# A change to a kernel

A Trainium2 kernel in Tile. Each change is traced through the code before it is run; then its result is given, and at the end why.

## The inputs

From the reference program:

~~~python
D_MODEL = 1024
BATCH = 1
SEQ = 512
DEPTH = 2
GRID_W = 64
CTX_LEN = 256
N_MIXERS = 4
MIX_CONV = 0
MIX_POOL = 1
MIX_MLA = 2
MIX_CHUNK = 3
BRANCH = D_MODEL
EPS = 1e-6
CONV_WIDTH = 31
POOL_WINDOWS = (2, 4, 8, 16)
POOL_GROUP = BRANCH // len(POOL_WINDOWS)
MLA_HEADS = D_MODEL // 128
MLA_NOPE = 128
MLA_ROPE = 64
MLA_V = 128
MLA_Q_RANK = 3 * D_MODEL // 8
MLA_KV_RANK = D_MODEL // 4
MLA_KVC = MLA_KV_RANK + MLA_ROPE
MLA_SCALE = (MLA_NOPE + MLA_ROPE) ** -0.5
ROPE_THETA = 10000.0
Q_BLOCK = 128
CHUNK = 128
CHUNK_GROUPS = 8
CHUNK_GC = BRANCH // CHUNK_GROUPS
DEPTH_2 = 1
SB_HEADS = 16
SB_HEAD_DIM = 64
SB_WIDTH = SB_HEADS * SB_HEAD_DIM
RET_HEADS = 4
RET_QK_DIM = 256
RET_V_DIM = 2 * RET_QK_DIM
RET_QK_WIDTH = RET_HEADS * RET_QK_DIM
RET_V_WIDTH = RET_HEADS * RET_V_DIM
N_BRANCH = 2
BLOCK = 128
D_FF = -(-8 * D_MODEL // (3 * 256)) * 256
ROPE_BASE = 10000.0
N_MOD = 6
IN_WIDTH = 3 * SB_WIDTH + 2 * RET_QK_WIDTH + 2 * RET_V_WIDTH + N_BRANCH * D_MODEL
def setup_inputs(seed=0):
    out = dict(first_inputs(seed))
    for name, value in second_inputs(seed + 1).items():
        if name != "x":
            out[name + "_2"] = value
    return out
def setup_inputs(seed=0):
    import zlib
    import numpy as np
    out = dict(_drawn_inputs(seed))
    spreads = {}
    factors = {'norm_g': 3.2,
     'b_mod': 5.792,
     'cv_db': 8.0,
     'cv_ln_g': 7.122,
     'cv_ln_b': 8.0,
     'pl_scale': 5.311,
     'g_norm1_2': 13.561,
     'b_branch_2': 62.926,
     'g_norm2_2': 13.07,
     'g_final_2': 8.145}
    for name, (base, spread) in spreads.items():
        noise = np.random.default_rng([zlib.crc32(name.encode()), seed]).standard_normal(out[name].shape)
        drawn = base * np.exp(spread * noise) if base else spread * noise
        out[name] = jnp.asarray(drawn.astype(out[name].dtype))
    for name, factor in factors.items():
        out[name] = (out[name] * factor).astype(out[name].dtype)
    return out
~~~

## The kernel

This version passes the check below. Parts that the changes do not touch are left out, as marked.

~~~python
import re
from contextlib import ExitStack
import numpy as np
import concourse.bass as bass
from concourse import mybir
from concourse._compat import with_exitstack
F32 = mybir.dt.float32
F32R = mybir.dt.float32r
AF = mybir.ActivationFunctionType
ALU = mybir.AluOpType
P = 128
T = 512
D = 1024
KC = D // P
DFF = 2816
NF = DFF // P
TAPS = 31
HALO = TAPS // 2
EPS = 1e-6
WINDOWS = (2, 4, 8, 16)
RET_HEADS = 4
BIG = -float(2.0 ** 100)
WIDE = T + 2 * 16
GB = 8
VEC = {}
# ... lines 26 to 33 left out
NVEC, NHEAD = _n, VEC["dw"]
def of(name, pairs):
    return [(name, k, m) for k, m in pairs]
def blocks_m_major(ms, ks):
    return [(k, m) for m in ms for k in ks]
def blocks_k_major(ms, ks):
    return [(k, m) for k in ks for m in ms]
HAND = {getattr(mybir.EngineType, e) for e in ("Activation", "Pool", "DVE", "PE")}
ON_DVE, ON_POOL, ON_PE = (0, 2), (1,), (3, 4, 5, 6, 7)
PLAN = (
    "v g p g l12 e g e p e l4 e p e v g bGG x12 v p e v e bAG v e v bGG e v2 g p2 g c3G p e g e g l13 bVG bVG p l5 "
    "e p bVG p v e bVG v2 x13 e p l6 bVG e l14 e bGV p bGG v e bGG v bGG p g v e p e c4V e bGG x14 l7 v bVV e g p "
    "bGG e bGG g p l15 v e2 v p g bAG x15 bGV g e l16 bVG v p2 e bAG p g p2 bGG p e v bGG e c5V l17 v2 p g x16 bVA "
    "e v x17 e bAG e v2 e bAG v bGG v bVG l18 p2 v e2 bGV e v x18 p e bAG c6V v bVG e p v2 p bGV p l19 bAG e2 c0V e "
    "g c7V x19 c2G l20 c1V l21 s x20 s g l22 x22 s g x21 z0V z1G g l23 y0GAV x23 z2G z3G y1GAV m y3GAV z5G y2GVV "
    "z7G z6G y5GAG m z4V g m y4GVV g m y7GAV m g y6VVG g m m g"
).split()
WAIT = {"v": 1, "q": 1, "k": 1, "min": 2, "max": 1, "split": 2, "exp": 3, "out": 0}
START = "FFSFFFSFFF"
STEP = "WOSFFF"
ON = {"sp": "VVV", "aa": "AVA"}
K8 = range(KC)
CV_FIRST = [0, 8, 1, 9, 2, 10, 3, 11]
CV_REST = [int(t[1:]) for t in PLAN if t[0] == "l"]
TAIL = blocks_k_major(range(6), K8) + blocks_m_major((6, 7), K8)
GRP = [(k, 2 * g + m) for g in range(4) for m in range(2) for k in (2 * g, 2 * g + 1)]
SBQ, SBK, SBV, RQ, RK, RV, RG, BRS, BRR = 0, 8, 16, 24, 32, 40, 56, 72, 80
def wide(base, n=4):
    return [(k, base + i) for k in K8 for i in range(n)]
SB_ORDER = "q0 k0 q1 k1 v0 q2 k2 q3 k3 v1 q4 k4 q5 k5 v2 q6 k6 q7 k7 v3".split()
def in2(name, i):
    if name == "v":
        return wide(SBV + 2 * i, 2)
    if name in "qk":
        return blocks_m_major(((SBQ if name == "q" else SBK) + i,), K8)
    if name == "rqk":
        return blocks_m_major((RQ + 2 * i, RQ + 2 * i + 1, RK + 2 * i, RK + 2 * i + 1), K8)
    if name == "rv":
        return wide(RV + 4 * i)
    if name == "rg":
        return blocks_m_major(range(RG + 4 * i, RG + 4 * i + 4), K8)
    return blocks_m_major(range(BRS, BRS + 16), K8)
BLOCKS = of("cv_w_in", blocks_k_major(CV_FIRST, K8) + blocks_m_major(CV_REST, K8)) + of("cv_w_out", TAIL)
BLOCKS += of("pl_w_in", blocks_m_major(range(16), K8)) + of("pl_w_grp", GRP) + of("pl_w_out", TAIL)
for _w in SB_ORDER:
    BLOCKS += of("w_in_2", in2(_w[0], int(_w[1:])))
for _h in range(RET_HEADS):
    if _h == 0:
        BLOCKS += of("w_in_2", in2("rqk", 0) + in2("rg", 0) + in2("rv", 0))
        BLOCKS += of("w_proj_sb_2", blocks_m_major(K8, K8))
    else:
        BLOCKS += of("w_in_2", in2("rv", _h) + in2("rg", _h))
    BLOCKS += of("w_in_2", in2("rqk", _h + 1) if _h + 1 < RET_HEADS else in2("br", 0))
    BLOCKS += of("w_proj_ret_2", blocks_m_major(K8, range(4 * _h, 4 * _h + 4)))
BLOCKS += of("w_out_2", TAIL)
for _i in range(NF):
    BLOCKS += of("w_ffn_in_2", blocks_m_major((_i, NF + _i), K8))
BLOCKS += of("w_ffn_out_2", blocks_m_major(range(8), range(NF)))
LEAD = 2
CROSS = {1: (4, 0, 3, 1, 5, 3, 4), 2: (4, 2, 5, 2, 7, 4, 2), 3: (4, 0, 3, 1, 5, 3, 2)}
@with_exitstack
def body(ctx: ExitStack, tc, ap, out):
    nc = tc.nc
    PS = bass.MemoryType.PSUM
    const = ctx.enter_context(tc.tile_pool(name="const", bufs=1))
    wst = ctx.enter_context(tc.tile_pool(name="wst", bufs=3))
    gst = ctx.enter_context(tc.tile_pool(name="gst", bufs=2))
    wsp = ctx.enter_context(tc.tile_pool(name="wsp", bufs=3))
    hp = ctx.enter_context(tc.tile_pool(name="hp", bufs=16))
    tiny = ctx.enter_context(tc.tile_pool(name="tiny", bufs=4))
    psm = ctx.enter_context(tc.tile_pool(name="psm", bufs=2, space=PS))
    psr = ctx.enter_context(tc.tile_pool(name="psr", bufs=2, space=PS))
    uid = [0]
    def nm(p):
        uid[0] += 1
        return f"{p}{uid[0]}"
    class Phase:
        def __init__(self, name, bufs):
            self.stack, self.name = ExitStack(), name
            self.pool = {}
            for t, n in bufs.items():
                kw = {"space": PS} if t in "zd" else {}
                n = n[0] if isinstance(n, tuple) else n
                self.pool[t] = self.stack.enter_context(tc.tile_pool(name=f"{name}_{t}", bufs=n, reuse_waits="tile", **kw))
        def close(self):
            self.stack.close()
    phase = [Phase("A", {"y": 4, "e": 14, "p": 2, "dg": 6, "v": 2, "c": 10, "a": 20, "z": 2, "d": 2})]
    def at(tag="a", dt=F32, n=T):
        return phase[0].pool[tag].tile([P, n], dt, tag=tag, name=nm(tag))
    def ht():
        return hp.tile([P, T], F32R, tag="h", name=nm("h"))
    def pm():
        return psm.tile([P, T], F32, tag="m", name=nm("m"))
    def pz():
        return at("z")
    def pd():
        return at("d")
    def pr():
        return psr.tile([P, T], F32, tag="r", name=nm("r"))
    def f(x):
        return x.bitcast(F32)
    mm = nc.tensor.matmul
    V, A, G = nc.vector, nc.scalar, nc.gpsimd
    HALF = (slice(0, 64), slice(64, 128))
    vec = const.tile([P, NVEC], F32, name="vec")
    crow = gst.tile([P, D], F32, tag="g", name="crow")[0:1, :]
    ident = const.tile([P, P], F32, name="ident")
    x = []
    with tc.high_priority(offset=20000):
        for k in range(KC):
            t = const.tile([P, T], F32, name=nm("x"))
            nc.sync.dma_start(out=t, in_=ap["xt"][k])
            x.append(t)
            if k == 0:
                nc.sync.dma_start(out=crow, in_=ap["c"])
        nc.sync.dma_start(out=vec[:, 0:NHEAD], in_=ap["vec"][:, 0:NHEAD])
        nc.sync.dma_start(out=ident, in_=ap["cst"][:, 0:P])
    def vc(name, i, n=1):
        return vec[:, VEC[name] + i:VEC[name] + i + n]
    def silu_c(name):
        t = const.tile([P, D], F32, tag="cb", name=nm("cb"))
        nc.sync.dma_start(out=t, in_=ap[name].broadcast_to((P, D)))
        A.activation(out=t, in_=t, func=AF.Silu)
        return t
    cb = []
    cstr = const.tile([P, 4 * P], F32R, name="cstr")
    identr, tri, upper, mask = (cstr[:, i * P:(i + 1) * P] for i in range(4))
    ones1 = const.tile([P, 1], F32, name="ones1")
    V.memset(ones1, 1.0)
    avg = const.tile([P, P], F32, name="avg")
    V.memset(avg, 1.0 / P)
    halfn = const.tile([P, 4], F32, name="halfn")
    V.memset(halfn, -0.5)
    mod = const.tile([P, 96], F32, name="mod")
    b1 = const.tile([P, 32], F32, name="b1")
    def bias_of(j):
        if j < 24:
            return b1[:, j - 8:j - 7] if 8 <= j < 16 else vc("b_mod0", j)
        if j < 48:
            j -= 24
            return b1[:, j:j + 1] if 8 <= j < 16 else vc("b_mod1", j)
        j -= 48
        if 8 <= j < 16:
            return b1[:, j + 8:j + 9]
        if 32 <= j < 40:
            return b1[:, j - 8:j - 7]
        return vc("b_ada", j)
    done, pace = [0], [0]
    def gemv():
        i = done[0]
        if i >= 96:
            return
        done[0] += 1
        if i == 48:
            cb.append(silu_c("c_2"))
        j = MOD_ORDER[i]
        with tc.high_priority(offset=3000):
            t = gst.tile([P, D], F32, tag="g", name=nm("gw"))
            nc.sync.dma_start(out=t, in_=ap["wmod"][j])
        product = V.tensor_tensor_reduce(
            out=t, in0=t, in1=cb[-1], scale=1.0, scalar=bias_of(j),
            op0=ALU.mult, op1=ALU.add, accum_out=mod[:, j:j + 1])
        tc.keep_in_program_order(product)
    def need(n):
        while done[0] < n:
            gemv()
    at_block, loaded, fetched, groups, lead, ahead = [0], [0], [], {}, [LEAD], [0]
    def fetch(n):
        while len(fetched) <= min(n, len(BLOCKS) // GB - 1):
            w = wst.tile([P, GB * P], F32, tag="w", name=nm("w"))
            with tc.high_priority(offset=3000):
                nc.sync.dma_start(out=w, in_=ap["weights"][len(fetched)])
            fetched.append(w)
    def group(g, engs=None):
        for _ in group_steps(g, engs):
            pass
        return groups[g]
    def group_steps(g, engs=None):
        while loaded[0] <= min(max(g, min(g + lead[0], at_block[0] // GB + 2)), len(BLOCKS) // GB - 1):
            n = loaded[0]
            loaded[0] += 1
            for _ in range(pace[0]):
                gemv()
            fetch(n + ahead[0])
            w, fetched[n] = fetched[n], None
            hi = wsp.tile([P, GB * P], F32R, tag="hi", name=nm("whi"))
            lo = wsp.tile([P, GB * P], F32R, tag="lo", name=nm("wlo"))
            A.copy(out=hi, in_=w)
            yield
            es = engs or (V if n else G,)
            for e, i in zip(es, range(0, GB * P, GB * P // len(es))):
                part = slice(i, i + GB * P // len(es))
                e.tensor_tensor(out=lo[:, part], in0=w[:, part], in1=f(hi[:, part]), op=ALU.subtract)
            groups[n] = hi, lo
            del w
    def block(i, n=1):
        g, r = divmod(at_block[0] + i, GB)
        hi, lo = group(g)
        return hi[:, r * P:(r + n) * P], lo[:, r * P:(r + n) * P]
    def mm3(o, l, r, first, last):
        mm(o, l[0], r[0], start=first, stop=False)
        mm(o, l[0], r[1], start=False, stop=False)
        mm(o, l[1], r[0], start=False, stop=last)
    def cols(hl, a, b):
        return hl[0][:, a:b], hl[1][:, a:b]
    turn = [0]
    def acc():
        turn[0] += 1
        return pm() if turn[0] % 2 else pz()
    def lin(src, ms, kn, evac, halves=False, acc=acc):
        if not halves:
            for m in ms:
                o = acc()
                for k in range(kn):
                    mm3(o, block(0), src[k], k == 0, k == kn - 1)
                    at_block[0] += 1
                evac(m, o, 0, T)
            return
        for a in (0, T // 2):
            b = a + T // 2
            for i, m in enumerate(ms):
                o = acc()
                for k in range(kn):
                    mm3(o[:, a:b], block(i * kn + k), cols(src[k], a, b), k == 0, k == kn - 1)
                evac(m, o, a, b)
        at_block[0] += len(ms) * kn
    def lin_k_steps(src, ms, kn, evac, banks=None):
        for k in range(kn):
            hi, lo = src(k) if callable(src) else src[k]
            ws = [block(i) for i in range(len(ms))]
            if k == 0:
                of = banks or (pm, pm, pz, pz, pd, pd, pr, pr)
                os = [of[i]() for i in range(len(ms))]
            if k == kn - 1:
                for o, w in zip(os, ws):
                    mm3(o, w, (hi, lo), False, True)
            else:
                for o, w in zip(os, ws):
                    mm(o, w[0], hi, start=k == 0, stop=False)
                    mm(o, w[1], hi, start=False, stop=False)
                for o, w in zip(os, ws):
                    mm(o, w[0], lo, start=False, stop=False)
            at_block[0] += len(ms)
            yield
        for i, m in enumerate(ms):
            evac(m, os[i], 0, T)
    def lin_k(*args):
        for _ in lin_k_steps(*args):
            pass
    def split(src, scale=None, into=None, tag="a"):
        hi, lo = into or (at(tag, F32R), at(tag, F32R))
        if scale is None:
            A.copy(out=hi, in_=src)
            V.tensor_sub(out=lo, in0=src, in1=f(hi))
        else:
            A.mul(out=hi, in_=src, mul=scale)
            V.scalar_tensor_tensor(out=lo, in0=src, scalar=scale, in1=f(hi), op0=ALU.mult, op1=ALU.subtract)
        return hi, lo
    def split_in(t, a=0, b=T, into=None, eng=None, n=T, tag="a"):
        hi, lo = into or (at(tag, F32R, n), at(tag, F32R, n))
        V.tensor_copy(out=hi[:, a:b], in_=t[:, a:b])
        (eng or V).tensor_tensor(out=lo[:, a:b], in0=t[:, a:b], in1=f(hi[:, a:b]), op=ALU.subtract)
        return hi, lo
    class Stat:
        def __init__(self, eng):
            self.n, self.acc, self.eng = 0, None, eng
        def add(self, t):
            self.n += 1
            if self.n == 1:
                self.acc = t
                return
            n = self.acc
            self.eng.tensor_tensor(out=n, in0=self.acc, in1=t, op=ALU.add)
    def colsum(ps, c0, tiles, a, b, first=True, last=True):
        for i, t in enumerate(tiles):
            for j in range(a // P, b // P):
                start = first and i == 0 and j == a // P
                mm(ps[:, c0 + j:c0 + j + 1], t[:, j * P:(j + 1) * P], ones1, start=start, stop=last and i == len(tiles) - 1, skip_group_check=True)
    def bcast(ps, r, a, b):
        for j in range(a // P, b // P):
            mm(ps[:, j * P:(j + 1) * P], r[:, j:j + 1].to_broadcast([P, P]), ident, start=True, stop=True)
    def rsqrt_steps(c, sq, n, a, b, rb, begun=False):
        j0, j1 = a // P, b // P
        colsum(c, 0, sq, a, b, not begun)
        yield
        v = tiny.tile([P, 4], F32, tag="v", name=nm("v"))
        V.tensor_scalar(out=v[:, j0:j1], in0=c[:, j0:j1], scalar1=1.0 / n, scalar2=EPS, op0=ALU.mult, op1=ALU.add)
        r = tiny.tile([P, 4], F32, tag="r", name=nm("r"))
        G.tensor_tensor(out=r[:, j0:j1], in0=v[:, j0:j1], in1=halfn[:, j0:j1], op=ALU.pow)
        yield
        bcast(rb, r, a, b)
    class Norm:
        def __init__(self, gcol, shcol, tag, eng=G, n=6):
            self.g, self.sh, self.tag = gcol, shcol, tag
            self.sum, self.n = Stat(eng), n
            self.late, self.tail = [], {}
            self.h = {}
        def chunk(self, m, a, b):
            if m < self.n:
                t = at(self.tag)
                A.activation(out=t, in_=x[m], func=AF.Square)
                if m >= 3 and self.n == 6:
                    self.late.append(t)
                else:
                    self.sum.add(t)
                return
            if m not in self.tail:
                self.tail[m] = at(self.tag)
            A.activation(out=self.tail[m][:, a:b], in_=x[m][:, a:b], func=AF.Square)
        def sum_half(self, m, a, b):
            V.tensor_tensor(out=self.sum.acc[:, a:b], in0=self.sum.acc[:, a:b], in1=self.tail[m][:, a:b], op=ALU.add)
        def sum_late(self):
            for t in self.late[1:] + [self.sum.acc]:
                V.tensor_tensor(out=self.late[0], in0=self.late[0], in1=t, op=ALU.add)
            self.sum.acc = self.late[0]
        def steps(self, a, b, early=False):
            if a == 0:
                self.sums, self.rb = pr(), pr()
            if early:
                colsum(self.sums, 0, [self.sum.acc], a, b, last=False)
                yield
            yield from rsqrt_steps(self.sums, [self.sum.acc] * (not early) + [self.tail[KC - 1]], D, a, b, self.rb, early)
        def stat(self, a, b):
            for _ in self.steps(a, b):
                pass
        def make_steps(self, k, a, b, pool=False):
# ... lines 360 to 363 left out
            V.scalar_tensor_tensor(out=t, in0=x[k][:, a:b], scalar=self.g(k), in1=self.rb[:, a:b], op0=ALU.mult, op1=ALU.mult)
            A.activation(out=hi[:, a:b], in_=t, func=AF.Identity, bias=self.sh(k))
            if pool:
                A.activation(out=t, in_=t, func=AF.Identity, bias=self.sh(k))
            yield
            if pool:
# ... lines 370 to 372 left out
        def make(self, *args):
            for _ in self.make_steps(*args):
                pass
        def makes(self, a, b):
            last = iter(())
            for k in range(KC):
                work = self.make_steps(k, a, b, k % 2)
                next(work)
                next(last, 0)
                last = work
                yield
            next(last, 0)
            yield
    geff = const.tile([P, 32], F32, name="geff")
    def make_geff(i, gname, sccol, k0=0, n=8):
        V.tensor_tensor(out=geff[:, 8 * i + k0:8 * i + k0 + n], in0=vc(gname, k0, n), in1=mod[:, sccol + k0:sccol + k0 + n], op=ALU.mult)
    NE = 64 * len(ON_PE)
    dwr, dwl = at("a", F32R, NE), at("a", F32, NE)
    dws = f(dwr), dwl
    diag = const.tile([P, P // 2], F32, name="diag")
    def taps():
        A.copy(out=dwr, in_=vc("dwe", 0, NE))
        V.tensor_sub(out=dwl, in0=vc("dwe", 0, NE), in1=f(dwr))
        V.tensor_tensor(out=diag, in0=ident[:, 0:P // 2], in1=ident[:, P // 2:P], op=ALU.add)
# ... lines 397 to 426 left out
    WY = T + 2 * HALO
    H2 = T // 2
    WE = H2 + 16
# ... lines 430 to 433 left out
    def tap(i, j):
        c = VEC["dw"] + i * TAPS + j
        return vec[:, c:c + 1]
    def conv_vector(chunks):
        ys = [ytile.pop(i) for i in chunks]
        for i in chunks:
            cv[i] = at("d")
        for j in range(TAPS):
            for y, i in zip(ys, chunks):
                if j == 0:
                    V.tensor_scalar(out=cv[i], in0=y[:, 0:T], scalar1=tap(i, 0), scalar2=vc("db", i), op0=ALU.mult, op1=ALU.add)
                else:
                    V.scalar_tensor_tensor(out=cv[i], in0=y[:, j:j + T], scalar=tap(i, j), in1=cv[i], op0=ALU.mult, op1=ALU.add)
            yield
    def conv_pool(i):
        y, o = ytile.pop(i), at("v")
        A.activation(out=o, in_=y[:, 0:T], func=AF.Identity, scale=tap(i, 0), bias=vc("db", i))
        for j in range(1, TAPS):
            p = at("p")
            A.mul(out=p, in_=y[:, j:j + T], mul=tap(i, j))
            G.tensor_tensor(out=o, in0=o, in1=p, op=ALU.add)
            if j == TAPS - 1:
                cv[i] = o
            yield
    def conv_tensor(i):
        ys, o = ytile.pop(i), pz()
        for g in range(2):
            for n in range(4):
                dg = early.pop(0)
                for j in range(4):
                    q = 15 - 4 * n - j
                    r = ys[g][0][:, q:q + H2], ys[g][1][:, q:q + H2]
                    mm3(o[:, g * H2:(g + 1) * H2], cols(dg, j * P, j * P + P), r, q == 15 and g == 0, q == 0 and g == 1)
                if g == 1 and n == 3:
                    cv[i] = o
                yield
    def conv_end(i, eng):
        v = cv.pop(i)
        if not shift:
            c = v
            if i not in ON_POOL:
                c = at("c")
                A.copy(out=c, in_=v)
            m = pr()
            mm(m, avg, c, start=True, stop=True)
            s = at("a")
# ... lines 480 to 492 left out
        q = at("v" if to_sum else "c")
        A.activation(out=q, in_=t, func=AF.Square)
        if not to_sum:
            to_sum.extend((t, q))
# ... lines 497 to 503 left out
    def ev_in(m, o, a, b):
# ... lines 505 to 507 left out
        if m < 16:
            i = m - 8
            s = at()
            A.activation(out=s, in_=o, func=AF.Sigmoid)
            v = pending.pop(i)
            if i in ON_PE:
# ... lines 514 to 528 left out
        t = at()
        A.activation(out=t, in_=o, func=AF.Silu)
        pending[m] = t
    def chain(make, chunks):
        for i in chunks:
            yield from make(i)
    def layer_stats():
        st = pr()
        colsum(st, 0, to_sum[:1], 0, T)
        colsum(st, 4, to_sum[1:], 0, T)
        yield
        mean = tiny.tile([P, 4], F32, tag="v", name=nm("mean"))
        V.tensor_scalar(out=mean, in0=st[:, 0:4], scalar1=1.0 / D, scalar2=None, op0=ALU.mult)
        msq = tiny.tile([P, 4], F32, tag="v2", name=nm("msq"))
        V.tensor_tensor(out=msq, in0=mean, in1=mean, op=ALU.mult)
        var = tiny.tile([P, 4], F32, tag="v3", name=nm("var"))
        V.scalar_tensor_tensor(out=var, in0=st[:, 4:8], scalar=1.0 / D, in1=msq, op0=ALU.mult, op1=ALU.subtract)
        V.tensor_scalar(out=var, in0=var, scalar1=EPS, scalar2=None, op0=ALU.add)
        rl = tiny.tile([P, 4], F32, tag="r", name=nm("rl"))
        G.tensor_tensor(out=rl, in0=var, in1=halfn, op=ALU.pow)
        mr = tiny.tile([P, 4], F32, tag="r2", name=nm("mr"))
        V.scalar_tensor_tensor(out=mr, in0=mean, scalar=-1.0, in1=rl, op0=ALU.mult, op1=ALU.mult)
        yield
        ln.extend((pr(), pr()))
        bcast(ln[0], rl, 0, T)
        bcast(ln[1], mr, 0, T)
        ln.append(at("c"))
        A.copy(out=ln[2], in_=ln[0])
# ... lines 557 to 559 left out
    def z_norm(k, eng):
        rb, mb, rs = ln
        t = yc[k]
        eng.tensor_tensor(out=t, in0=t, in1=rb if eng is V else rs, op=ALU.mult)
        V.tensor_tensor(out=t, in0=t, in1=mb, op=ALU.add)
        A.activation(out=t, in_=t, func=AF.Silu, scale=vc("ln_g", k), bias=vc("ln_b", k))
    def z_gate(k, eng, eng_hi, eng_lo):
        t = yc.pop(k)
        eng.tensor_tensor(out=t, in0=t, in1=pending.pop(16 + k), op=ALU.mult)
        hi, lo = zs[k] = at("a", F32R), at("a", F32R)
        if eng_hi is A:
            A.copy(out=hi, in_=t)
        else:
            V.tensor_copy(out=hi, in_=t)
        eng_lo.tensor_tensor(out=lo, in0=t, in1=f(hi), op=ALU.subtract)
    def residual(gate, norm):
        def ev(m, o, a, b):
            V.scalar_tensor_tensor(out=x[m][:, a:b], in0=o[:, a:b], scalar=gate(m), in1=x[m][:, a:b], op0=ALU.mult, op1=ALU.add)
            norm.chunk(m, a, b)
        return ev
    def crossing(which, src, ev, norm, half, free, *tiles):
        (a0, b0), (a1, b1) = LEFT, RIGHT = (0, T // 2), (T // 2, T)
        left, right = norm.steps(*LEFT), norm.steps(*RIGHT)
        makes = norm.makes(*LEFT), norm.makes(*RIGHT)
        def part(i, o, src, a, b, ks=range(KC)):
            for k in ks:
                mm3(o[:, a:b], block(i * KC + k), cols(src[k], a, b), k == 0, k == KC - 1)
        sum_left, cast_left, first_makes, sum_right, cast_right, *lags = CROSS[which]
        lead[0], g = 0, at_block[0] // GB
        o = half()
        part(0, o, src, *LEFT)
        ev(6, o, *LEFT)
        o = half()
        part(1, o, src, *LEFT)
        norm.sum_late()
        ev(7, o, *LEFT)
        norm.sum_half(6, *LEFT)
        o = free()
        part(0, o, src, *RIGHT, range(sum_left))
        next(left)
        next(left)
        group(g + 2)
        part(0, o, src, *RIGHT, range(sum_left, KC))
        ev(6, o, *RIGHT)
        norm.sum_half(6, *RIGHT)
        at_block[0] += KC
        weights = group_steps(g + 3, (V, G))
        next(weights)
        o = free()
        part(0, o, src, *RIGHT, range(cast_left))
        next(left, 0)
        part(0, o, src, *RIGHT, range(cast_left, KC))
        at_block[0] += KC
        for k in range(first_makes):
            next(makes[0])
            if k == 1:
                next(weights, 0)
        ev(7, o, *RIGHT)
        res = [of() for of in tiles]
        n = len(res)
        def his(a, b, i, k):
            o, w, t = res[i][:, a:b], block(i * KC + k), norm.h[k][0][:, a:b]
            mm(o, w[0], t, start=k == 0, stop=False)
            mm(o, w[1], t, start=False, stop=False)
        def los(a, b, i, k):
            mm(res[i][:, a:b], block(i * KC + k)[0], norm.h[k][1][:, a:b], start=False, stop=k == KC - 1)
        for half, lag in zip((LEFT, RIGHT), lags):
            for step in range(KC + lag * n):
                if half is LEFT:
                    next(makes[0], 0)
                for i in range(n):
                    k = step - lag * i
                    if 0 <= k < KC:
                        his(*half, i, k)
                    if 0 <= k - lag < KC:
                        los(*half, i, k - lag)
                if half is LEFT and step == sum_right:
                    next(right)
                    next(right)
                if half is LEFT and step == cast_right:
                    next(right, 0)
                    group(g + 4, (V, G))
                    for _ in makes[1]:
                        pass
        at_block[0] += n * KC
        lead[0] = LEAD
        turn[0] = 1
        return res
    running = {"p": chain(conv_pool, ON_POOL), "e": chain(conv_tensor, ON_PE), "v": conv_vector(ON_DVE)}
    with tc.manual_schedule(engines=HAND):
        n0 = Norm(lambda k: geff[:, k:k + 1], lambda k: mod[:, k:k + 1], "c")
        A.preload_act_table_set("silu_and_others")
        cb.append(const.tile([P, D], F32, tag="cb", name=nm("cb")))
        os = [at("z"), at("d")]
        for i, o in enumerate(os):
            mm(o, ones1[0:1, :].to_broadcast([1, P]), crow[:, i * T:(i + 1) * T], start=True, stop=True)
        sq = Stat(V)
        for k in range(KC):
            t = at("c")
            A.activation(out=t, in_=x[k], func=AF.Square)
            sq.add(t)
            if k in (5, 6):
                A.activation(out=cb[0][:, (k - 5) * T:(k - 4) * T], in_=os[k - 5], func=AF.Silu)
        n0.rb = pr()
        def first():
            for i, (name, c) in enumerate((("b_mod0", 8), ("b_mod1", 8), ("b_ada", 8), ("b_ada", 32))):
                V.tensor_scalar(out=b1[:, 8 * i:8 * i + 8], in0=vc(name, c, 8), scalar1=1.0, scalar2=None, op0=ALU.add)
            need(1)
            yield
            need(2)
            make_geff(0, "norm_g0", 8, 0, 1)
            block(0)
            with tc.high_priority(offset=3000):
                nc.sync.dma_start(out=vec[:, NHEAD:], in_=ap["vec"][:, NHEAD:])
            yield
        lead[0] = 0
        work = first()
        for _ in rsqrt_steps(pr(), [sq.acc], D, 0, T, n0.rb):
            next(work)
        lead[0] = 1
        lin_k(h0, CV_FIRST, KC, ev_in)
        lead[0], ahead[0] = LEAD, 1
        engine = {"V": V, "A": A, "G": G}
        raw, zs = {}, [None] * KC
        n1 = Norm(lambda k: geff[:, 8 + k:9 + k], lambda k: mod[:, 24 + k:25 + k], "c")
        ev_out = residual(lambda m: mod[:, 16 + m:17 + m], n1)
        products = lin_k_steps(lambda k: zs[k], range(6), KC, ev_out)
        for act in PLAN:
            kind, n, on = re.fullmatch(r"([a-z])(\d*)([A-Z]*)", act).groups()
            n = int(n or 1)
            if kind == "l":
                lin(n0.h, (n,), KC, lambda m, o, a, b: raw.update({m: o}), acc=pm)
            if kind == "x" or kind == "l" and n < 8:
                ev_in(n, raw.pop(n), 0, T)
            elif kind in running:
                for _ in range(n):
                    next(running[kind], 0)
            elif kind == "b":
                for _ in range(n):
                    early.append(diagonals(*later.pop(0), [engine[e] for e in on]))
            elif kind == "g":
                need(done[0] + n)
            elif kind == "c":
                conv_end(n, engine[on])
            elif kind == "s":
                next(stats)
            elif kind == "z":
                z_norm(n, engine[on])
            elif kind == "y":
                z_gate(n, *[engine[e] for e in on])
            elif kind == "m":
                next(products)
        need(40)
        make_geff(1, "norm_g1", 32)
        for _ in products:
            pass
        first = crossing(1, zs, ev_out, n1, pr, pz, pm, pm, pz)
    cst = at()
    nc.sync.dma_start(out=cst, in_=ap["cst"])
    V.tensor_copy(out=cstr, in_=cst)
    cnt = []
    for i in range(4):
        t = at("v" if i < 2 else "p")
        nc.scalar.dma_start(out=t, in_=ap["cnt"][i])
        cnt.append(t)
    pooled, sg = {}, {}
    def pool_chunk(m, v):
        w = WINDOWS[m // 2]
        W = T + 16
        cur, n = v, 1
        while n < w:
            s = at("y", F32, W)
            G.tensor_tensor(out=s[:, 0:W - 2 * n + 1], in0=cur[:, 0:W - 2 * n + 1], in1=cur[:, n:W - n + 1], op=ALU.add)
            cur, n = s, 2 * n
        t = at("c")
        G.tensor_tensor(out=t, in0=cur[:, 8 - w // 2:8 - w // 2 + T], in1=cnt[m // 2], op=ALU.mult)
        V.tensor_sub(out=t, in0=t, in1=v[:, 8:8 + T])
        pooled[m] = split_in(t)
    vt = {}
    def ev_pl(m, o, a, b):
        if m < 8:
            if m not in vt:
                vt[m] = at("y", F32, T + 16)
                V.memset(vt[m][:, 0:8], 0.0)
                V.memset(vt[m][:, 8 + T:16 + T], 0.0)
            A.copy(out=vt[m][:, 8 + a:8 + b], in_=o[:, a:b])
            if b == T:
                pool_chunk(m, vt.pop(m))
        else:
            t = at("dg" if m < 12 else "a")
            A.activation(out=t, in_=o, func=AF.Silu)
            sg[m - 8] = t
    for m, o in enumerate(first):
        ev_pl(m, o, 0, T)
    for m in range(len(first), 16):
        lin(n1.h, (m,), KC, ev_pl)
        need(done[0] + (2 if m < 6 else 1))
    z1 = [None] * KC
    def ev_g(m, o, a, b):
        t = at("c")
        V.scalar_tensor_tensor(out=t, in0=o, scalar=vc("pl_scale", m), in1=sg.pop(m), op0=ALU.mult, op1=ALU.mult)
        hi, lo = z1[m] = at("a", F32R), at("a", F32R)
        A.copy(out=hi, in_=t)
        (G if m % 2 else V).tensor_tensor(out=lo, in0=t, in1=f(hi), op=ALU.subtract)
    for g in range(4):
        lin([pooled[2 * g], pooled[2 * g + 1]], (2 * g, 2 * g + 1), 2, ev_g)
    n2 = Norm(lambda k: geff[:, 16 + k:17 + k], lambda k: mod[:, 48 + k:49 + k], "c")
    ev = residual(lambda m: mod[:, 40 + m:41 + m], n2)
    with tc.manual_schedule(engines=HAND):
        tc.keep_in_program_order(A.preload_act_table_set("natural_log_exp_and_others"))
        for k, _ in enumerate(lin_k_steps(z1, range(6), KC, ev)):
            need(min(64, done[0] + 2))
            if k == KC - 1:
                need(64)
                make_geff(2, "g1", 56)
        first = crossing(2, z1, ev, n2, pr, pm, pz, pz)
    phase[0].close()
    phase[0] = Phase("B", {"o": 8, "s": 14, "u": (8, T // 2), "g": 6, "a": 20, "z": 4})
    h = n2.h
    BANKS = ([(0, 0, T)], [(1, 0, T - P), (3, T - P, P)], [(2, 0, 2 * P)])
    WHERE = {j: (n, off, w) for n, bank in enumerate(BANKS) for j, off, w in bank}
    q_, k_, v_, osb = {}, {}, {}, []
    def lin_in(m):
        o = pm()
        for k in range(KC):
            mm3(o, block(0), h[k], k == 0, k == KC - 1)
            at_block[0] += 1
            if k == KC // 2 - 1:
                yield
        return o
# ... lines 790 to 810 left out
    def run(task):
        for wait in task[1]:
            if wait:
                task[0] = wait
                return
        tasks.remove(task)
    def post(work):
        tasks.append([0, work])
        run(tasks[-1])
        return work
    def tick():
        for t in list(tasks):
            t[0] -= 1
            if t[0] <= 0:
                run(t)
    def finish(work):
        for t in list(tasks):
            while t[1] is work and t in tasks:
                run(t)
    def split_steps(o, t):
        A.copy(out=t[:, :, 0, :], in_=o)
        yield WAIT["v"]
        V.tensor_sub(out=t[:, :, 1, :], in0=o, in1=f(t[:, :, 0, :]))
    def sb_q(i, o):
        q_[i] = [at("a", F32R) for _ in HALF]
        for t, a in zip(q_[i], HALF):
            A.mul(out=t[a], in_=o[a], mul=0.125)
        yield WAIT["q"]
        for t, a, b in zip(q_[i], HALF, HALF[::-1]):
            V.scalar_tensor_tensor(out=t[b], in0=o[a], scalar=0.125, in1=f(t[a]), op0=ALU.mult, op1=ALU.subtract)
    def sb_k(i, o):
        res, lo = [at("a", F32R) for _ in HALF], at("a", F32R)
        k_[i] = res, lo
        for t, a in zip(res, HALF):
            A.copy(out=t[a], in_=o[a])
        yield WAIT["k"]
        for t, a in zip(res, HALF):
            V.tensor_sub(out=lo[a], in0=o[a], in1=f(t[a]))
        for t, a, b in zip(res, HALF, HALF[::-1]):
            V.tensor_copy(out=t[b], in_=f(t[a]))
    def sb_tile(n, dt=F32):
        return at("u", dt, T // 2) if n == 2 else at("s", dt)
    def sb_split(t, n, w, on):
        hi, lo = sb_tile(n, F32R), sb_tile(n, F32R)
        if on[n] == "A":
            A.copy(out=hi[:, 0:w], in_=t[:, 0:w])
        else:
            V.tensor_copy(out=hi[:, 0:w], in_=t[:, 0:w])
        G.tensor_tensor(out=lo[:, 0:w], in0=t[:, 0:w], in1=f(hi[:, 0:w]), op=ALU.subtract)
        return hi, lo
    def sb_scores(hd):
# ... lines 862 to 866 left out
        for n in (1, 2, 0):
            bank = BANKS[n]
            z = pz() if n < 2 else pr()
            w = bank[-1][1] + bank[-1][2]
            for bi, (j, off, wj) in enumerate(bank):
# ... lines 872 to 880 left out
        def softplus():
            ts = {n: sb_tile(n) for n in zs}
            yield WAIT["min"]
            for n, (z, w) in zs.items():
                V.tensor_scalar(out=ts[n][:, 0:w], in0=z[:, 0:w], scalar1=40.0, scalar2=None, op0=ALU.min)
                A.activation(out=ts[n][:, 0:w], in_=ts[n][:, 0:w], func=AF.Exp)
                A.activation(out=ts[n][:, 0:w], in_=ts[n][:, 0:w], func=AF.Ln, bias=1.0)
            yield WAIT["max"]
            for n, (z, w) in zs.items():
# ... lines 890 to 900 left out
    def sb_weights(zs, sp, work):
# ... lines 902 to 909 left out
        def exps():
            es = {n: sb_tile(n) for n in zs}
            for n, (z, w) in zs.items():
                A.activation(out=es[n][:, 0:w], in_=z[:, 0:w], func=AF.Exp)
            yield WAIT["exp"]
            for n, (z, w) in zs.items():
                aa[n] = sb_split(es[n], n, w, ON["aa"])
# ... lines 917 to 926 left out
        def total():
            if hd % 2 == 0:
                osb.append(at("o"))
            t = osb[i][r, :]
            A.copy(out=t, in_=o[HALF[1 - hd % 2], :])
            yield WAIT["out"]
            V.tensor_tensor(out=t, in0=o[r, :], in1=t, op=ALU.add)
        post(total())
    rot = []
    def ret_qk(hd):
        if not rot:
            for i in range(2):
                rot.append(at("g"))
                nc.scalar.dma_start(out=rot[i], in_=ap["rot"][i])
        res = []
        for base in (RQ, RK):
# ... lines 943 to 954 left out
    def fill_all():
        for w, o in zip(SB_ORDER, first):
            finish(post((sb_q if w[0] == "q" else sb_k)(int(w[1:]), o)))
        for w in SB_ORDER[len(first):]:
            yield from sb_lin(w)
        yield from ret_qk(0)
        for e in range(4):
            o = yield from lin_in(RG + e)
            gate0.append(at("g"))
            V.tensor_copy(out=gate0[-1], in_=o)
            yield
    gate0 = []
    fill = fill_all()
    def go(n):
        for _ in range(n):
            next(fill, 0)
            tick()
# ... lines 972 to 1000 left out
    def ret_gate(hd):
        sg = []
        def ev(m, o, a, b):
            t = at("s")
            A.activation(out=t, in_=o, func=AF.Silu)
            sg.append(t)
        lin(h, range(RG + 4 * hd, RG + 4 * hd + 4), KC, ev)
        return sg
    def lin_tok():
        os = [pz() if j < 2 else pm() for j in range(4)]
        for k in range(KC):
            wh, wl = block(0, 4)
            at_block[0] += 4
            for j, o in enumerate(os):
                hh, hl = cols(h[k], j * P, j * P + P)
                mm(o, hh, wh, start=k == 0, stop=False)
                mm(o, hh, wl, start=False, stop=False)
                mm(o, hl, wh, start=False, stop=k == KC - 1)
        return [split(o) for o in os]
    def ret_scores(hd, q, k_):
        dec = at("s")
        nc.scalar.dma_start(out=dec, in_=ap["dec"][hd])
        sc = {}
        for bank, of in zip(BANKS, (pr, pr, pz)):
            z = of()
            n = bank[-1][1] + bank[-1][2]
# ... lines 1027 to 1040 left out
    def ret_out(sc, v, sg, meanwhile):
        sq = Stat(G)
        oo = []
        for e in range(4):
# ... lines 1045 to 1052 left out
            q2 = at("s")
            A.activation(out=q2, in_=o, func=AF.Square)
            sq.add(q2)
        rb = pr()
        next(meanwhile)
        for i, _ in enumerate(rsqrt_steps(pr(), [sq.acc], 512, 0, T, rb)):
            if i == 1:
                next(meanwhile)
# ... lines 1061 to 1070 left out
    def ev_sb(m, o, a, b):
        psb[m] = at()
        A.copy(out=psb[m], in_=o)
    def ev_ret(m, o, a, b):
        if m not in pret:
            pret[m] = at("o")
            A.copy(out=pret[m], in_=o)
        else:
            V.tensor_tensor(out=pret[m], in0=o, in1=pret[m], op=ALU.add)
    gret, merged = {}, [None] * KC
    def ev_br(m, o, a, b):
        t = at("s")
        A.activation(out=t, in_=o, func=AF.Sigmoid, bias=vc("b_br", m - BRS))
        if m < BRR:
            G.tensor_tensor(out=psb[m - BRS], in0=t, in1=psb[m - BRS], op=ALU.mult)
        else:
            m -= BRR
            G.tensor_tensor(out=pret[m], in0=pret[m], in1=t, op=ALU.mult)
            G.tensor_tensor(out=pret[m], in0=pret[m], in1=psb.pop(m), op=ALU.add)
            gret[m] = t
    def ev_last(m, o, a, b):
        t = gret.pop(m)
        V.tensor_tensor(out=t, in0=o, in1=t, op=ALU.mult)
        V.tensor_tensor(out=t, in0=t, in1=pret.pop(m), op=ALU.add)
        hi, lo = at("a", F32R), at("a", F32R)
        A.copy(out=hi, in_=t)
        (G if m % 2 else V).tensor_tensor(out=lo, in0=t, in1=f(hi), op=ALU.subtract)
        merged[m] = hi, lo
    def ret_branches():
        for m in range(BRS, BRS + 16):
            lin(h, (m,), KC, ev_br)
            yield
    def pairwise(steps):
        for i, _ in enumerate(steps):
            if i % 2:
                yield
    psb, pret = {}, {}
    for hd in range(RET_HEADS):
        q, k_ = ret_in.pop(hd)
        if hd == 0:
            osb = [split_in(osb[i], into=(at("o" if i else "s", F32R), at("s", F32R))) for i in range(KC)]
        v = lin_tok()
        sc = ret_scores(hd, q, k_)
        if hd == 0:
            lin(osb, range(8), KC, ev_sb)
            sg = gate0
            for t in sg:
                tc.keep_in_program_order(A.activation(out=t, in_=t, func=AF.Silu))
        else:
            sg = ret_gate(hd)
        res = ret_out(sc, v, sg, pairwise(ret_qk(hd + 1)) if hd < RET_HEADS - 1 else ret_branches())
        del sc, v, sg
        if hd < RET_HEADS - 1:
            lin(res, range(8), 4, ev_ret)
        else:
            lin(res, range(8), 4, ev_last)
    pace[0] = 0
    n3 = Norm(lambda k: geff[:, 24 + k:25 + k], lambda k: mod[:, 72 + k:73 + k], "s")
    ev = residual(lambda m: mod[:, 64 + m:65 + m], n3)
    with tc.manual_schedule(engines=HAND):
        for k, _ in enumerate(lin_k_steps(merged, range(6), KC, ev, (pr, pr, pz, pz, pz, pz))):
            need(min(88, done[0] + 2))
            if k == KC - 1:
                need(88)
                make_geff(3, "g2", 80)
        first = crossing(3, merged, ev, n3, pm, pz, pm, pm)
    phase[0].close()
    phase[0] = Phase("C", {"c": 8, "a": 44, "z": 4})
    h = n3.h
    u2 = [None] * NF
    sil = {}
    def ev_f(m, o, a, b):
        if m < NF:
            if m not in sil:
                sil[m] = at("c")
            A.activation(out=sil[m][:, a:b], in_=o[:, a:b], func=AF.Silu)
            return
        i = m - NF
        t = sil[i]
        V.tensor_tensor(out=t[:, a:b], in0=o[:, a:b], in1=t[:, a:b], op=ALU.mult)
        u2[i] = split_in(t, a, b, u2[i])
    for m, o in zip((0, NF), first):
        ev_f(m, o, 0, T)
    for i in range(1, NF):
        lin(h, (i, NF + i), KC, ev_f)
        need(min(96, done[0] + 1))
    fin = Norm(None, None, "c", n=7)
    ev = residual(lambda m: mod[:, 88 + m:89 + m], fin)
    lin(u2, range(7), NF, ev)
    ON_G = (1, 3, 5)
    def result(a, b):
        rs = at("c")
        A.copy(out=rs[:, a:b], in_=fin.rb[:, a:b])
        for n, ks in enumerate(((0,), (1, 2), (3, 4), (5, 6), (7,))):
            ts = f(ht()).rearrange("p (k t) -> p k t", k=2)[:, 0:len(ks), :]
            for i, k in enumerate(ks):
                if k in ON_G:
                    G.tensor_tensor(out=ts[:, i, :], in0=scaled[k][:, a:b], in1=rs[:, a:b], op=ALU.mult)
                else:
                    V.scalar_tensor_tensor(out=ts[:, i, :], in0=x[k][:, a:b], scalar=vc("gf", k), in1=fin.rb[:, a:b], op0=ALU.mult, op1=ALU.mult)
            (nc.scalar if n % 2 and a else nc.sync).dma_start(out=out[ks[0]:ks[-1] + 1, :, a:b].rearrange("k p t -> p k t"), in_=ts)
    with tc.manual_schedule(engines=HAND):
        scaled = {}
        for k in ON_G:
            scaled[k] = at("c")
            A.mul(out=scaled[k], in_=x[k], mul=vc("gf", k))
        steps = iter(())
        for a in (0, T // 2):
            b = a + T // 2
            o = acc()
            for k in range(NF):
                mm3(o[:, a:b], block(k), cols(u2[k], a, b), k == 0, k == NF - 1)
                if k in (4, 5, 10):
                    next(steps, 0)
                if k == 10 and a:
                    result(0, a)
                if k == 16:
                    steps = fin.steps(a, b, True)
                    next(steps)
            ev(7, o, a, b)
        for _ in steps:
            pass
        result(a, b)
    phase[0].close()
MOD_ORDER = []
for _i in range(8):
    MOD_ORDER += [_i, 8 + _i]
MOD_ORDER += list(range(16, 96))
def columns(v):
    return np.ascontiguousarray(np.asarray(v, np.float32).reshape(-1, P).T)
def tables():
    i = np.arange(P)
    ident = np.eye(P)
    tri = -(i[:, None] >= i[None, :]).astype(np.float64)
    upper = -(i[:, None] < i[None, :]).astype(np.float64)
    mask = np.where(i[:, None] >= i[None, :], BIG, 0.0)
    cst = np.concatenate([ident, tri, upper, mask], 1).astype(np.float32)
    t = np.arange(T)
    cnt = np.stack([1.0 / (np.minimum(t + w // 2, T) - np.maximum(t - w // 2, 0)) for w in WINDOWS])
    cnt = np.ascontiguousarray(np.broadcast_to(cnt[:, None], (4, P, T))).astype(np.float32)
    gamma = 1.0 - 2.0 ** (-5.0 - np.arange(RET_HEADS))
    diff = t[None, :] - i[:, None]
    dec = np.stack([np.where(diff >= 0, g ** np.maximum(diff, 0), 0.0) / 16.0 for g in gamma]).astype(np.float32)
    inv = (np.float32(10000.0) ** (-np.arange(0, 256, 2, dtype=np.float32) / np.float32(256))).astype(np.float32)
    ang = (inv[:, None] * t[None, :].astype(np.float32)).astype(np.float64)
    rot = np.stack([np.cos(ang), np.sin(ang)]).astype(np.float32)
    return {"cst": cst, "cnt": cnt, "dec": dec, "rot": rot}
def taps_by_half(dw, db):
    w = np.zeros((2, P // 2, len(ON_PE), 2, 32), np.float32)
    for n, i in enumerate(ON_PE):
        t = np.ascontiguousarray(dw[:, i * P:(i + 1) * P].T).reshape(2, P // 2, TAPS).transpose(1, 0, 2)[:, :, ::-1]
        w[0, :, n, :, 1:32] = t
        w[1, :, n, :, 0:31] = t
    b = np.stack([db.reshape(8, 2, P // 2)[i] for i in ON_PE]).reshape(2 * len(ON_PE), P // 2).T
    return w.reshape(P, -1), np.concatenate([b, b], 0)
def arrays_of(i):
    i = {k: np.asarray(v) for k, v in i.items()}
    a = {}
    a["xt"] = np.ascontiguousarray(i["x"][0].T).reshape(KC, P, T)
    a["c"], a["c_2"] = i["c"].reshape(1, D), i["c_2"].reshape(1, D)
    wm = np.concatenate([i["w_mod"][0].T, i["w_mod"][1].T, i["w_ada_2"][0].T], 0).reshape(96, P, D)
    a["wmod"] = np.ascontiguousarray(wm)
    dw = i["cv_dw"][0]
    a["vec"] = np.concatenate([
        columns(i["norm_g"][0]), columns(i["norm_g"][1]), columns(i["b_mod"][0]), columns(i["b_mod"][1]), columns(i["b_ada_2"][0]),
        np.ascontiguousarray(dw.T.reshape(8, P, TAPS).transpose(1, 0, 2)).reshape(P, 8 * TAPS),
        columns(i["cv_db"][0]), *taps_by_half(dw, i["cv_db"][0]), columns(i["cv_ln_g"][0]), columns(i["cv_ln_b"][0]), columns(i["pl_scale"][0]),
        columns(i["g_norm1_2"][0]), columns(i["g_norm2_2"][0]), columns(i["g_final_2"]),
        columns(i["b_branch_2"][0]),
    ], 1)
    w = {n: i[n][0].reshape(i[n].shape[1] // P, P, -1, P) for n in dict.fromkeys(b[0] for b in BLOCKS) if n != "pl_w_grp"}
    g = i["pl_w_grp"][0].reshape(4, 2, P, 2, P)
    b = np.stack([g[m // 2, k % 2, :, m % 2, :] if n == "pl_w_grp" else w[n][k, :, m, :] for n, k, m in BLOCKS])
    a["weights"] = np.ascontiguousarray(b.reshape(-1, GB, P, P).transpose(0, 2, 1, 3)).reshape(-1, P, GB * P)
    a.update(tables())
    return a
def kernel(**inputs):
    import concourse.bacc as bacc
    import concourse.tile as tile
    from concourse.bass_utils import run_bass_kernel_spmd
    nc = bacc.Bacc("TRN2", target_bir_lowering=False, num_devices=1)
    arrays = arrays_of(inputs)
    ap = {n: nc.dram_tensor(f"in_{n}", a.shape, mybir.dt.from_np(a.dtype), kind="ExternalInput").ap() for n, a in arrays.items()}
    out = nc.dram_tensor("out_x", (KC, P, T), F32, kind="ExternalOutput").ap()
    with tile.TileContext(nc) as tc:
        body(tc, ap, out)
    r = run_bass_kernel_spmd(nc, [{f"in_{n}": a for n, a in arrays.items()}], core_ids=[0])
    got = np.asarray(r.results[0]["out_x"])
    return np.ascontiguousarray(got.reshape(D, T).T).reshape(1, T, D)
~~~

## The check

Each version is built for the chip and then run in the instruction-level simulator with its race detector on. The run must end, and the outputs must be finite and agree with the reference within bounds. A version can fail by a data race, a semaphore race, a deadlock, NaN or inf, wrong values, a read of memory that it has not written, or a refusal by the build. The simulator fills memory that was never written with NaN and refuses most reads of bytes that still belong to an earlier tile. Tile gives a tile its slot at its first write; tiles of one tag take their slots in the order in which the code first writes them, while other ready work may be reordered; a deadlock over slots is found when the kernel is built. The race detector takes semaphore waits and drains, with what follows from them, as order. Queue order serves between TensorE's matmuls and transposes, except in the row-tile case below; on another engine it does not order a compute instruction's write after an earlier compute instruction's read, whatever the distance. It also counts as data races, when nothing orders them, two engines on one PSUM bank and 32-partition quadrant, reads included; two matmuls from different row tiles of one tiling mode into one bank and quadrant; and two Pool instructions in which different Q7 cores both read or both write the same 16 partitions, the cores being counted from each operand's start partition. A wait on an engine's compute instruction covers its earlier compute instructions. Most reads of SBUF or PSUM bytes last written under another tensor's name are refused, padding included.

## Change 1, to the kernel above

~~~diff
--- before.py
+++ after.py
@@ -138,6 +138,7 @@
     vec = const.tile([P, NVEC], F32, name="vec")
     crow = gst.tile([P, D], F32, tag="g", name="crow")[0:1, :]
     ident = const.tile([P, P], F32, name="ident")
+    ccol = const.tile([P, KC], F32, name="ccol")
     x = []
     with tc.high_priority(offset=20000):
         for k in range(KC):
@@ -148,6 +149,7 @@
                 nc.sync.dma_start(out=crow, in_=ap["c"])
         nc.sync.dma_start(out=vec[:, 0:NHEAD], in_=ap["vec"][:, 0:NHEAD])
         nc.sync.dma_start(out=ident, in_=ap["cst"][:, 0:P])
+        nc.sync.dma_start(out=ccol, in_=ap["ccol"])
     def vc(name, i, n=1):
         return vec[:, VEC[name] + i:VEC[name] + i + n]
     def silu_c(name):
@@ -190,6 +192,12 @@
         with tc.high_priority(offset=3000):
             t = gst.tile([P, D], F32, tag="g", name=nm("gw"))
             nc.sync.dma_start(out=t, in_=ap["wmod"][j])
+        if j in MOD_ON_PE:
+            o = pr()
+            for k in range(KC):
+                mm(o[:, 0:1], t[:, k * P:(k + 1) * P], ccol[:, k:k + 1], start=k == 0, stop=k == KC - 1)
+            A.activation(out=mod[:, j:j + 1], in_=o[:, 0:1], func=AF.Identity, bias=bias_of(j))
+            return
         product = V.tensor_tensor_reduce(
             out=t, in0=t, in1=cb[-1], scale=1.0, scalar=bias_of(j),
             op0=ALU.mult, op1=ALU.add, accum_out=mod[:, j:j + 1])
@@ -679,6 +687,7 @@
         lead[0] = 1
         lin_k(h0, CV_FIRST, KC, ev_in)
         lead[0], ahead[0] = LEAD, 1
+        A.activation(out=ccol, in_=ccol, func=AF.Silu)
         engine = {"V": V, "A": A, "G": G}
         raw, zs = {}, [None] * KC
         n1 = Norm(lambda k: geff[:, 8 + k:9 + k], lambda k: mod[:, 24 + k:25 + k], "c")
@@ -1196,6 +1205,7 @@
 for _i in range(8):
     MOD_ORDER += [_i, 8 + _i]
 MOD_ORDER += list(range(16, 96))
+MOD_ON_PE = set(range(16, 29))
 def columns(v):
     return np.ascontiguousarray(np.asarray(v, np.float32).reshape(-1, P).T)
 def tables():
@@ -1229,6 +1239,9 @@
     a["xt"] = np.ascontiguousarray(i["x"][0].T).reshape(KC, P, T)
     a["c"], a["c_2"] = i["c"].reshape(1, D), i["c_2"].reshape(1, D)
     wm = np.concatenate([i["w_mod"][0].T, i["w_mod"][1].T, i["w_ada_2"][0].T], 0).reshape(96, P, D)
+    a["ccol"] = np.ascontiguousarray(a["c"].reshape(KC, P).T)
+    for j in MOD_ON_PE:
+        wm[j] = wm[j].reshape(P, KC, P).transpose(2, 1, 0).reshape(P, D)
     a["wmod"] = np.ascontiguousarray(wm)
     dw = i["cv_dw"][0]
     a["vec"] = np.concatenate([
~~~

### Trace

**Step 1. The diff, hunk by hunk.**
- Hunk 1: `ccol = const.tile([P, KC], F32, name="ccol")`, an SBUF tile of 128 x 8 fp32, 32 bytes per partition.
- Hunk 2: one SP DMA fills `ccol` from `ap["ccol"]`.
- Hunk 3: in `gemv()`, for `j in MOD_ON_PE`, a `pr()` tile (pool psr, tag "r", 2 banks), eight matmuls of `t` slices with `ccol` columns, an ACT Identity into `mod[:, j:j + 1]`, then a return before the DVE product.
- Hunk 4: Silu on `ccol` in place, after `lin_k(h0, ...)`.
- Hunk 5: `MOD_ON_PE = set(range(16, 29))`, 13 indices.
- Hunk 6: host array `ccol`, and 13 rearranged rows of `wm`.

**Step 2. Space for `ccol`.** Sizes are bytes per partition, padded to 32. `vec`: 112 + 248 + 8 + 320 + 10 + 16 + 8 + 24 + 16 = 762 columns, 3048, padded 3072. Const: 3072 + ident 512 + x 16384 + cb 4096 + cstr 2048 + ones1 32 + avg 512 + halfn 32 + mod 384 + b1 128 + geff 128 + diag 256 = 27584. Then wst 12288, gst 8192, wsp 2 x 12288 = 24576, hp 32768, tiny 5 tags x 4 x 32 = 640. The base is 106048.

Phase B: o 16384 + s 28672 + u 8192 + g 12288 + a 40960 = 106496, which gives 212544. Phase C: 52 x 2048 = 106496, the same. Phase A, if the "e" tiles are `WE` = 272 columns (1088 bytes): 8704 + 15232 + 4096 + 12288 + 4096 + 20480 + 40960 = 105856. The Trainium skill's SBUF page gives about 208 KiB usable, 212992 if exact. With 32 more, phases B and C reach 212576, so a few hundred bytes remain. Omitted lines could hold another small tile; on the printed lines it fits.

**Step 3. Who writes `ccol` before its first read?** The DMA writes all 128 x 8 elements: the host shape is `reshape(KC, P).T`, (128, 8). Silu then reads and writes the same bytes under the same name, and the matmuls read afterwards. Could a matmul read raw `c`? That needs a `gemv` with j at least 16 before hunk 4. `MOD_ORDER` puts 0, 8, 1, 9, ..., 7, 15 at i = 0..15 and j = i from 16 on. `need(1)` and `need(2)` come first; the body of `h0` is not printed. The plan has 24 "g" tokens and is followed by `need(40)`, so 16 done at the plan's start fits. `pace` starts at 0 and no printed line raises it before the plan. The first PE index is therefore the plan's first "g", after the Silu. Closed, apart from the unseen `h0`.

**Step 4. Which "g" tokens use the PE?** The first 13 run i = 16..28. Counting: two before `l12`, one after it, one just before `bGG x12`, two before `c3G`, two before `l13`, one before `c4V`, two before `l15`, and two more around `x15`. The 13th is the last "g" before `l16`. The 14th, j = 29, returns to DVE with `cb[-1]`, still the first vector because `silu_c("c_2")` waits for i == 48.

**Step 5. Can the two "r" slots deadlock?** Before the plan, `n0.rb` and the rsqrt tile serve `h0`; then the last two banks of `lin_k`, m = 3 and 11, are `pr()`. Those are evacuated in the loop ending `lin_k_steps`; `ev_in` is partly unseen, but `pending.pop(i)` for m = 11 takes m = 3 in that loop. In the plan, `lin` uses `acc=pm`, `conv_tensor` uses `pz`, and products use pm, pz, pd. `conv_end` takes `m = pr()` once at `c3G`, with its readers partly left out. Even a held `m` leaves one slot, and each gemv needs one only until its own Identity.

`layer_stats` takes `st` and then two long-lived `ln` banks. Its first "s" follows `l21`, well after the 13th "g". No PE gemv waits on an `ln` slot.

**Step 6. Cycles through gst and the queues.** `t` has two slots; the DMA for gemv n follows the release of an earlier holder, likely n-2. For i = 16 and 17 the former users are DVE products of the `h0` stage. For i = 18 the release follows the eight matmuls of i = 16, earlier in PE program order. For i = 29, a DVE product, its slot was last read by i = 27's matmuls. Every wait points back in program order, and SP is not in `HAND`, so its DMAs need not be held in an unfavourable order. The matmul to Identity edge also runs forward. No cycle.

**Step 7. Matmul legality and banks.** Trip k = 0: lhsT `t[:, 0:128]`, 128 x 128 fp32; rhs `ccol[:, 0:1]`; out `o[:, 0:1]`; start True. Trip k = 3 has start and stop False. Trip k = 7 reads `t[:, 896:1024]` with stop True. Both operands are fp32 in SBUF, and the output is one fp32 column in one bank. The eight are consecutive on PE, so no other `start` clears the bits in this bank. The Trainium skill's PSUM page says `first_mm` clears the bank and quadrants written; `o` holds its own padded bank, which keeps other groups out. K = M = 128, so there are no distinct row tiles. ACT reads `o` after the eighth matmul by a tracked dependency, and the next owner waits for that read.

**Step 8. Numbers.** `wm[j]` as (p, k, q) transposed by (2, 1, 0) is (q, k, p); its reshape puts w[p, 128k+q] at row q, column 128k+p. The matmul gives out[p] = sum over q of w[p, 128k+q] * silu(c[128k+q]), since `ccol[q,k]` is c[128k+q]. Summing k = 0..7 covers all 1024. `concatenate` makes a fresh writable array, and the final reshape copies before assignment. Correct.

**Step 9. Bias and consumers.** j = 16..23 gives `vc("b_mod0", j)`; j = 24..28 gives `vc("b_mod1", 0..4)`, [P,1] columns ahead of "dw" and so in the head DMA. Column j of `mod` goes out once, from ACT instead of DVE. `ev_out` reads `mod[:, 16 + m]` only when products finish; n1's shift reads 24..28 in `crossing(1, ...)`. Both follow every write in code order, and Tile generates the cross-engine waits. Columns 29 on still come from DVE.

**Step 10. ACT neighbours.** Silu and Identity are already used under `silu_and_others`, as in `ev_in` and `conv_pool`. The early return drops a DVE product and its pin; the new PE and ACT instructions stand inside `manual_schedule(engines=HAND)`. That closes the ordering.

**Step 11. Forecast.** No fault survives. The riskiest new access is the PE write into the shared "r" banks; it closes because the 13th "g" precedes the first "s", where `ln.extend((pr(), pr()))` holds both. The remaining doubts are the narrow space margin and the unseen body of `h0`. A pass is forecast.

Verdict before the run: it passes the check (chance of passing: 86 in 100).

### Result

The version passed the check.

## Why change 1 passed

A near version deadlocked:

~~~text
DeadlockException: Deadlock detected!
Tile cb612_3476 (needed by I-3477, InstDMACopy from kernel.py::157) is waiting for a slot of tag 'cb' of pool 'const' (bufs=1); all of that tag's slots are held by cb11_146.
Tile gw423_2486 (needed by I-2487, InstDMACopy from kernel.py::194) is waiting for a slot of tag 'g' of pool 'gst' (bufs=2); all of that tag's slots are held by gw394_2330, gw397_2350.
Tile w425_2498 (needed by I-2499, InstDMACopy from kernel.py::213) is waiting for a slot of tag 'w' of pool 'wst' (bufs=3); all of that tag's slots are held by w387_2286, w400_2363, w408_2411.
[cut]
~~~

From that version to this one:

~~~diff
--- before.py
+++ after.py
@@ -1206,5 +1206,5 @@
     MOD_ORDER += [_i, 8 + _i]
 MOD_ORDER += list(range(16, 96))
-MOD_ON_PE = set(range(16, 40))
+MOD_ON_PE = set(range(16, 29))
 def columns(v):
     return np.ascontiguousarray(np.asarray(v, np.float32).reshape(-1, P).T)
~~~

The place most easily broken is the "r" ring: `psr` has `bufs=2`, and the new path calls `o = pr()`. At the third "s", `ln.extend((pr(), pr()))` takes both slots, held until the last `z_norm` has read `rb` and `mb`. `MOD_ON_PE = set(range(16, 29))` keeps this safe: its thirteenth and last column falls on the last "g" before `l16`, before any "s".

With `range(16, 40)`, the plan's 18th "g" (j = 33) comes just after the third "s". Its matmuls wait for `ln`'s slots, and its Identity waits on those matmuls. The engines in `HAND` keep code order, so the ACT copy of `y0GAV` waits behind that Identity and the V subtract behind the copy. Later V steps such as `z4V` must still read `ln`: a cycle.

The message shows the jam downstream: `gw423` lacks a "g" slot, held by `gw394` and `gw397`, and weight tiles queue too. The names fit the 18th and 19th "g" (one "r" and one `x21` tile lie between), so that pairing is likely; no printed line names tag "r". The rule, a new tile waiting for a slot whose release stands behind it, comes from the code and the message.

On a chip. No chip run of this version is shown, and a pass in the simulator leaves that open.

The trace in hindsight. The forecast was right. Step 5 decided it: the PE columns end before `layer_stats` claims the "r" banks. A false step: step 11 says "precedes the first "s", where `ln.extend((pr(), pr()))` holds both"; the generator yields twice earlier, so `ln.extend` runs at the third "s", and the first takes only `st`. The conclusion is unaffected. The other counts recompute: 23 "g" tokens, 762 columns, 212576 bytes. The pass settles the space margin for the build and the unseen `h0` doubt for this run. Step 2 guessed the "e" width, step 3 rested on the unprinted `h0`, and step 5 on left-out lines of `conv_end`.

To carry over. When work in a hand-ordered schedule starts borrowing a slot of a two-buffer PSUM tag, find the stretch where other tiles hold both slots, and check that no borrower's place in the plan falls inside it.
